# A change to a kernel

A Trainium2 kernel in Tile. Each change is traced through the code before it is run; then its result is given, and at the end why.

## The inputs

From the reference program:

~~~python
D_MODEL = 1024
BATCH = 1
SEQ = 512
DEPTH = 1
HEAD_DIM = 64
D_RWKV = D_MODEL // 2
RWKV_HEADS = D_RWKV // HEAD_DIM
DECAY_LORA = 64
ICL_LORA = 64
GATE_LORA = 128
RWKV_GN_EPS = 64e-5
D_MOBA = D_MODEL // 2
MOBA_HEADS = D_MOBA // HEAD_DIM
MOBA_BLOCK = 256
MOBA_TOPK = 3
MOBA_Q_CHUNK = 32
D_SSM = D_MODEL // 2
SSM_GROUP = 16
SSM_GROUPS = D_SSM // SSM_GROUP
SSM_STATE = 64
N_BRANCHES = 3
N_EXPERT_GROUPS = 4
EXPERTS_PER_GROUP = 8
N_EXPERTS = N_EXPERT_GROUPS * EXPERTS_PER_GROUP
EXPERT_TOPK = 2
D_EXPERT = D_MODEL // 4
MOE_BLOCK = 512
LN_EPS = 1e-5
DEEPNORM_ALPHA = (2 * DEPTH) ** 0.25
DEEPNORM_BETA = (8 * DEPTH) ** -0.25
NEG_INF = -1e30
RWKV_COLS = 3 * D_RWKV + DECAY_LORA + ICL_LORA + GATE_LORA
MOBA_COLS = 3 * D_MOBA
OFF_MOBA = RWKV_COLS
OFF_SSM = OFF_MOBA + MOBA_COLS
OFF_GATE = OFF_SSM + D_SSM
D_IN_PROJ = OFF_GATE + N_BRANCHES * D_MODEL
kernel_name = 'hybrid_rwkv7_moba_s5_hmoe_deepnorm'
~~~

The reference program's inputs, by name, type and shape:

~~~text
x: float32 [1, 512, 1024]
w_in: float32 [1, 1024, 6912]
rwkv_mu: float32 [1, 1792]
rwkv_w0: float32 [1, 512]
rwkv_w2: float32 [1, 64, 512]
rwkv_a0: float32 [1, 512]
rwkv_a2: float32 [1, 64, 512]
rwkv_g2: float32 [1, 128, 512]
rwkv_k_k: float32 [1, 512]
rwkv_k_a: float32 [1, 512]
rwkv_r_k: float32 [1, 8, 64]
rwkv_ln_w: float32 [1, 512]
rwkv_ln_b: float32 [1, 512]
ssm_a_re: float32 [1, 32, 64]
ssm_a_im: float32 [1, 32, 64]
ssm_b_re: float32 [1, 32, 64, 16]
ssm_b_im: float32 [1, 32, 64, 16]
ssm_c_re: float32 [1, 32, 16, 64]
ssm_c_im: float32 [1, 32, 16, 64]
ssm_d: float32 [1, 512]
ssm_log_dt: float32 [1, 32]
ssm_glu_w: float32 [1, 512, 1024]
ssm_glu_b: float32 [1, 1024]
w_up_rwkv: float32 [1, 512, 1024]
w_up_moba: float32 [1, 512, 1024]
w_up_ssm: float32 [1, 512, 1024]
gate_b: float32 [1, 3072]
w_out: float32 [1, 1024, 1024]
ln1_w: float32 [1, 1024]
ln1_b: float32 [1, 1024]
router_group_w: float32 [1, 1024, 4]
router_group_b: float32 [1, 4]
router_expert_w: float32 [1, 1024, 32]
router_expert_b: float32 [1, 32]
expert_w_gate: float32 [1, 32, 1024, 256]
expert_w_up: float32 [1, 32, 1024, 256]
expert_w_down: float32 [1, 32, 256, 1024]
ln2_w: float32 [1, 1024]
ln2_b: float32 [1, 1024]
~~~

## The kernel

This version passes the check below. Parts that the changes do not touch are left out, as marked.

~~~python
import math
from contextlib import ExitStack, contextmanager
import numpy as np
import concourse.bass as bass
import concourse.tile as tile
from concourse import mybir
from concourse.masks import make_identity
F32 = mybir.dt.float32
F32R = mybir.dt.float32r
BF16 = mybir.dt.bfloat16
I32 = mybir.dt.int32
AF = mybir.ActivationFunctionType
OP = mybir.AluOpType
AX = mybir.AxisListType
PSUM = bass.MemoryType.PSUM
DRAM = bass.MemoryType.DRAM
P = 128
T = 512
D = 1024
KD = D // P
NT = T // P
# ... lines 22 to 25 left out
ALPHA = 2.0 ** 0.25
NE = 32
NP = NE // 2
CAP = 64
NOV = 16
NCOL = NE + NOV
# ... lines 32 to 49 left out
COS_C = _fit(lambda r: np.cos(r), 9)
# ... lines 51 to 75 left out
VCOL = {}
# ... lines 77 to 84 left out
def lay_out(I):
# ... lines 86 to 88 left out
    o["xT"] = x.T.reshape(KD, P, T).transpose(1, 0, 2)
# ... lines 90 to 92 left out
    o["wt"] = np.stack([w[:, :, cols[c:c + P]].transpose(1, 0, 2) for _, c in TILES])
    o["wv"] = w[:, :, COL_V:COL_V + 512].reshape(KD, P, 4, P)
    v = np.zeros((P, NV), np.float32)
    def put(nm, a):
        a = a.reshape(-1, P).T
# ... lines 98 to 116 left out
    up = np.stack([f["w_up_" + n] for n in ("rwkv", "moba", "ssm")])
    o["up"] = up.reshape(3, 4, P, 8, P).transpose(0, 3, 2, 1, 4)
# ... lines 119 to 125 left out
    dn = f["expert_w_down"].reshape(NE, 2, P, D).transpose(0, 2, 1, 3).reshape(NE, P, 2 * D)
    o["ex"] = np.concatenate([gu, dn], 2)
    return {k: np.ascontiguousarray(a) for k, a in o.items()}
class PE:
    def __init__(self, eng):
        self.eng, self.t = eng, 0.0
    def matmul(self, out, lhsT, rhs, **kw):
        n = 1
        for d in rhs.shape[1:]:
            n *= d
        passes = 4 if lhsT.dtype == F32 else 1
        self.t += max(n * passes, 64) / 2400
        return self.eng.matmul(out, lhsT=lhsT, rhs=rhs, **kw)
    def transpose(self, out, x, ident):
        self.t += 2 * P / 2400
        return self.eng.transpose(out, x, ident)
class Trunk:
# ... lines 143 to 146 left out
        live = [[self.pe.t, s] for s in streams]
# ... lines 148 to 160 left out
    def pool(self, name, side="left", **kw):
        kw.setdefault("bufs", 1)
        kw.setdefault("reuse_waits", "tile")
        return self.tc.tile_pool(name=name, side=side, **kw)
    def build(self):
        tc = self.tc
        with ExitStack() as ctx:
            e = ctx.enter_context
            self.ps = [e(tc.tile_pool(name="ps", bufs=5, space=PSUM)), None]
            self.nb = 0
            self.scr = e(tc.tile_pool(name="scr", bufs=1, space=DRAM))
            self.const = e(self.pool("const"))
            self.consts()
            self.yd = {br: self.scr.tile([4, P, T], F32, name="yd" + br) for br in "BC"}
            with tc.manual_schedule(engines={mybir.EngineType.PE}):
                with ExitStack() as cx:
# ... lines 177 to 180 left out
                    with self.banks(3), self.pool("ybc") as yp, self.pool("gate", "right") as self.gp, \
                            self.pool("ssm", "right") as self.sp, self.pool("attn", "right") as self.ap:
# ... lines 183 to 185 left out
                    with tc.tile_pool(name="psi", bufs=1, space=PSUM) as self.pi, \
                            self.pool("yx", "right") as yx, self.pool("rw", "right") as self.rp:
                        self.yf["A"] = yx.tile([P, 4, T], F32, name="yfA")
# ... lines 189 to 193 left out
                    self.we0 = e(self.pool("we0", "right"))
                    self.kp = e(self.pool("keep", "right"))
                    rt = ExitStack()
                    self.rt = rt.enter_context(self.pool("route", "right"))
                    with self.pool("lnr", "right") as self.lp:
                        self.route_consts()
                        begun = self.out_proj()
                self.we1 = e(self.pool("we1"))
# ... lines 202 to 211 stand in the diff
                next(g)
            except StopIteration as e:
                return e.value
    @contextmanager
    def banks(self, n):
        with self.tc.tile_pool(name="ps2", bufs=n, space=PSUM) as self.ps[1]:
            yield
        self.ps[1] = None
    def bank(self, shape=(P, 512)):
        self.nb = (self.nb + 1) % 8
        pool = self.ps[1] if self.ps[1] and self.nb % 3 == 2 else self.ps[0]
        return pool.tile(list(shape), F32, name="bank", tag="bank")
# ... lines 224 to 226 left out
    def consts(self):
        nc, cp = self.nc, self.const
        self.ident = cp.tile([P, P], F32, name="ident")
        make_identity(nc, self.ident)
# ... lines 231 to 242 left out
    def split(self, src, hi, lo, scale=None, eng=None):
        nc = self.nc
        h = hi.bitcast(F32)
        if scale is None:
            nc.scalar.activation(hi, src, AF.Copy)
            (eng or nc.gpsimd).tensor_tensor(lo, src, h, op=OP.subtract)
        else:
            nc.scalar.activation(hi, src, AF.Copy, scale=scale)
            nc.vector.scalar_tensor_tensor(lo, src, scale, h, op0=OP.mult, op1=OP.subtract)
    def load_x(self, pool):
        nc, xp = self.nc, self.xp
        self.xhi = xp.tile([P, KD, T], F32R, name="xhi", tag="xhi")
        self.xlo = xp.tile([P, KD, T], F32R, name="xlo", tag="xlo")
        self.xh, self.xl = ([t[:, k] for k in range(KD)] for t in (self.xhi, self.xlo))
        for k in range(KD):
            r = pool.tile([P, T], F32, name="xraw", tag="y", bufs=4) if k < 4 else self.ap.tile([P, T], F32, name="xraw", tag="s", bufs=AHEAD + 1)
            with self.tc.high_priority():
                nc.sync.dma_start(r, self.a["xT"][:, k])
                self.split(r, self.xhi[:, k], self.xlo[:, k], eng=nc.vector)
    def weights(self, src, pool=None, bufs=3):
        nc = self.nc
        with self.tc.high_priority():
            raw = self.w.tile([P, 4, P], F32, name="raw", tag="raw", bufs=3)
            nc.sync.dma_start(raw, src)
# ... lines 267 to 270 left out
    def mm3(self, ps, w, xh, xl, k0, first, last, fine=False):
        hi, lo = w
        for i in range(4):
            k = k0 + i
            self.pe.matmul(ps, lhsT=hi[:, i], rhs=xh[k], start=(first and i == 0), stop=False)
            self.pe.matmul(ps, lhsT=hi[:, i], rhs=xl[k], start=False, stop=False)
            self.pe.matmul(ps, lhsT=lo[:, i], rhs=xh[k], start=False, stop=(last and i == 3))
# ... lines 278 to 280 left out
        ps = self.bank()
# ... lines 282 to 285 left out
    def up(self, src, y, fine=False):
        ps = self.bank()
        yield from self.mm3(ps, self.weights(src), y[0], y[1], 0, True, True, fine)
        return ps
    def group_norm(self, Y):
# ... lines 291 to 299 left out
        v.tensor_tensor(Yf, Yf, mv[:, :, 0:1].to_broadcast([P, n, C]), op=OP.subtract)
        v.tensor_tensor(Yf, Yf, rs.unsqueeze(2).to_broadcast([P, n, C]), op=OP.mult)
        return Y
    def rsqrt(self, pool, x, eps, n):
# ... lines 304 to 308 left out
        nc.vector.tensor_scalar(t.bitcast(I32), xe.bitcast(I32), 1, None, op0=OP.logical_shift_right)
        nc.vector.tensor_scalar(y.bitcast(I32), t.bitcast(I32), -1, 0x5F3759DF - (2 ** 31 if n == 1 else 0), op0=OP.mult, op1=OP.add)
# ... lines 311 to 313 left out
        for _ in range(3) if n > 1 else ():
# ... lines 315 to 318 left out
    def rwkv_setup(self):
# ... lines 320 to 328 left out
        self.cstart = rp.tile([P, T], F32, name="cstart")
# ... lines 330 to 344 left out
        ps = yield from self.proj(nm)
# ... lines 346 to 348 left out
        nc.scalar.activation(z, ps, AF.Copy, scale=self.mu1[:, i:i + 1])
# ... lines 350 to 444 left out
    def rwkv_mid(self, hf):
# ... lines 446 to 464 left out
        for c2 in range(NC // 2):
            ps = self.bank((P, 2, 2, P))
            pva = self.bank((P, 2, 2, P))
            cs = slice(2 * c2, 2 * c2 + 2)
# ... lines 469 to 474 left out
            for ci in range(2):
                src = pva[64 * ci:64 * ci + 64].rearrange("p k q (r t) -> p k (q r) t", r=2)
# ... lines 477 to 532 left out
    def rwkv_chain(self, hf):
# ... lines 534 to 556 left out
        for c4 in range(NC // 4):
# ... lines 558 to 561 left out
            cs = slice(4 * c4, 4 * c4 + 4)
            v.tensor_tensor(N[:, cs], pn, pc[:, :, cs].rearrange("p q c -> p c q").unsqueeze(3).to_broadcast([P, 4, 2, C]), op=OP.mult)
            yield 0.0
        for c2 in range(NC // 2):
            pm = self.bank((P, 2, 2, P))
            cs = slice(2 * c2, 2 * c2 + 2)
# ... lines 568 to 586 left out
        for c in range(1, NC - 1):
            ps = self.bank((P, 2, C))
            Sn = rp.tile([P, 2, C], F32, name=f"S{c + 1}")
            for q in range(2):
                pe.matmul(ps[:, q], lhsT=M[q][:, c], rhs=S[c][:, q], start=True, stop=True)
                v.scalar_tensor_tensor(Sn[:, q], ps[:, q], pc[:, q, c:c + 1], N[:, c, q], op0=OP.mult, op1=OP.add)
                if q == 0:
                    S.append(Sn)
# ... lines 595 to 606 left out
    def rwkv_post(self, hf):
# ... lines 608 to 611 left out
        for q in range(2):
            pr = 2 * hf + q
            pt, pg = self.bank((P, NT, P)), self.bank()
            for tt in range(NT):
                pe.transpose(pt[:, tt], yn[:, tt, q].rearrange("p r i -> p (r i)"), self.ident)
            pe.matmul(pg, lhsT=self.g2[:, pr * P:(pr + 1) * P], rhs=self.xg, start=True, stop=True)
            y = self.yf["A"][:, pr]
            t = rp.tile([P, T], F32, name="yt", tag="yt")
            v.tensor_scalar(t, pt.rearrange("p t c -> p (t c)"), self.v("ln_w", pr), self.v("ln_b", pr), op0=OP.mult, op1=OP.add)
# ... lines 621 to 623 left out
    def attn_setup(self):
        nc, ap = self.nc, self.ap
        W = T + P * 3
        self.dist = dist = ap.tile([P, W], F32, name="dist")
        di = dist.bitcast(I32)
        nc.gpsimd.iota(di, pattern=[[-1, W]], base=W - T, channel_multiplier=1)
        nc.gpsimd.tensor_copy(dist, di)
        nc.gpsimd.affine_select(out=dist, in_=dist, pattern=[[-1, W]], compare_op=OP.is_ge, fill=1e33, base=W - T, channel_multiplier=1)
    def all_values(self):
        ps = [self.bank() for _ in range(NT)]
# ... lines 634 to 640 left out
        for tt in range(NT):
            self.nc.scalar.activation(vt[:, tt], ps[tt], AF.Copy)
        return vt
    def qk(self, j):
        nc, sc = self.nc, HEAD ** -0.5
        new = lambda nm, bufs: self.ap.tile([P, T], F32R, name=nm, tag=nm, bufs=bufs)
        hs = slice(0, 64), slice(64, P)
        ps = yield from self.proj(f"mq{j}")
        q = [new(f"q{i}", 2) for i in range(2)]
        with self.tc.high_priority():
            for i in range(2):
                nc.scalar.activation(q[i][hs[i]], ps[hs[i]], AF.Copy, scale=sc)
            for i in range(2):
                nc.vector.scalar_tensor_tensor(q[i][hs[1 - i]], ps[hs[i]], sc, q[i][hs[i]].bitcast(F32), op0=OP.mult, op1=OP.subtract)
        ps = yield from self.proj(f"mk{j}")
        k, kl = [new(f"k{i}", 1) for i in range(2)], new("kl", 1)
        with self.tc.high_priority():
# ... lines 658 to 660 left out
            for i in range(2):
                nc.vector.tensor_tensor(kl[hs[i]], ps[hs[i]], k[i][hs[i]].bitcast(F32), op=OP.subtract)
        return q, (k, kl)
    def scores(self, q, k, j, par, qt):
# ... lines 665 to 667 left out
        ps = self.bank()
# ... lines 669 to 671 left out
        s = ap.tile([P, T], F32, name="s", tag="s", bufs=AHEAD + 1)
# ... lines 673 to 675 left out
        v.tensor_reduce(st[:, 0:1], s[:, :n], axis=AX.X, op=OP.max, negate=True)
        self.nc.scalar.activation(s[:, :n], s[:, :n], AF.Exp, bias=st[:, 0:1], accum_out=st[:, 1:2])
        v.reciprocal(st[:, 2:3], st[:, 1:2])
        self.nc.scalar.activation(s[:, :n], s[:, :n], AF.Copy, scale=st[:, 2:3])
        return s
    def turned(self, s, pt, qt):
        pt4 = self.bank((P, 4, P))
        for kt in range(qt + 1):
            self.pe.transpose(pt4[:, kt], s[:, kt * P:(kt + 1) * P], self.ident)
        for kt in range(qt + 1):
            o = (qt - kt) * P
            if kt % 2 == 0:
                self.nc.scalar.activation(pt[kt][:, o:o + P], pt4[:, kt], AF.Copy)
            else:
                self.nc.vector.tensor_copy(pt[kt][:, o:o + P], pt4[:, kt])
    def values(self, j, vt, PT):
# ... lines 692 to 695 left out
                               start=(kt == 0), stop=(kt == NT - 1))
        y = self.yp.tile([P, T], F32, name="yB", tag="y", bufs=4)
        self.nc.scalar.activation(y, po, AF.Copy)
        self.nc.sync.dma_start(self.yd["B"][j], y)
        self.dbg("yB", j, y)
# ... lines 701 to 706 stand in the diff
        late, done = [], []
        for j in range(4):
            q, k = got
            more = self.qk(j + 1) if j < 3 else None
            PT = [[ap.tile([P, T - kt * P], F32, name=f"PT{kt}", tag=f"PT{kt}_{par}") for kt in range(NT)] for par in range(2)]
            for i in range(8):
                qt, par = divmod(i, 2)
                sc = self.scores(q, k, j, par, qt)
                late.append((self.turned, (sc, PT[par], qt)))
                yield from self.late(late, AHEAD)
                for _ in range(1 if more and i % 2 else 0):
# ... lines 718 to 720 left out
                        got, more = e.value, None
                        break
                yield (0.0 if more else 1.0)
            late.append((self.values, (j, vt, PT)))
            if more:
# ... lines 726 to 731 stand in the diff
            f(*a)
            yield 1.0
    def horner(self, pool, eng, z, cs, last, name):
        n = z.shape[-1]
        acc = pool.tile([P, n], F32, name=name)
        eng.tensor_scalar(acc, z, float(cs[-1]), None, op0=OP.mult)
        for c in cs[-2:0:-1]:
            eng.scalar_tensor_tensor(acc, acc, float(c), z, op0=OP.add, op1=OP.mult)
        if last is None:
            eng.tensor_scalar(acc, acc, float(cs[0]), None, op0=OP.add)
        else:
            eng.scalar_tensor_tensor(acc, acc, float(cs[0]), last, op0=OP.add, op1=OP.mult)
        return acc
    def exp_exact(self, pool, eng, x, name):
# ... lines 746 to 749 left out
        ki = pool.tile([P, n], I32, name=name + "i")
        eng.tensor_scalar(xc, x, -88.5, 89.0, op0=OP.max, op1=OP.min)
        eng.tensor_scalar(k, xc, 1.0 / math.log(2.0), MAGIC, op0=OP.mult, op1=OP.add)
        eng.tensor_scalar(k, k, MAGIC, None, op0=OP.subtract)
# ... lines 754 to 761 left out
    def cmul(self, eng, outr, outi, ar, ai, br, bi, t1, t2):
        eng.tensor_tensor(t1, ar, br, op=OP.mult)
        eng.tensor_tensor(t2, ai, bi, op=OP.mult)
        eng.tensor_tensor(t1, t1, t2, op=OP.subtract)
# ... lines 766 to 769 left out
    def ssm_setup(self):
# ... lines 771 to 776 left out
        new = lambda nm, *s, dt=F32: sp.tile([P, *s], dt, name=nm, tag=nm)
# ... lines 778 to 787 left out
        eng.tensor_scalar(k, k, MAGIC, None, op0=OP.subtract)
# ... lines 789 to 793 left out
        cs = self.horner(sp, eng, z, COS_C, None, "cs")
        t1, t2 = new("ct1", 4, 16), new("ct2", 4, 16)
        def powers(nm, first):
# ... lines 797 to 799 left out
            first(L)
            for n in (1, 2, 4):
                b = [L[:, i, n:n + 1].to_broadcast([P, n, 16]) for i in range(2)]
# ... lines 803 to 805 left out
        def first_l(L):
            eng.tensor_tensor(L[:, 0, 1], mag, cs, op=OP.mult)
# ... lines 808 to 816 left out
        tt = lambda o, a, b, op: eng.tensor_tensor(o, a, b, op=op)
# ... lines 818 to 820 left out
        nc.vector.reciprocal(den, den)
        eng.tensor_scalar(nr, lr, 1.0, None, op0=OP.subtract)
# ... lines 823 to 828 left out
        tt(s1, s1, s2, OP.subtract)
        tt(c_i, s1, den, OP.mult)
        bbr, bbi, w1, w2 = (new(n, 16, 16) for n in ("bbr", "bbi", "bw1", "bw2"))
        bc = lambda x: x.unsqueeze(2).to_broadcast([P, 16, 16])
# ... lines 833 to 839 left out
    def ssm(self):
# ... lines 841 to 843 left out
        for b in range(2):
            U.append((yield from self.ssm_u(b)))
# ... lines 846 to 873 left out
    def ssm_in(self, b):
        gs = slice(8 * b, 8 * b + 8)
# ... lines 876 to 879 left out
    def ssm_out(self, b):
        gs = slice(8 * b, 8 * b + 8)
# ... lines 882 to 920 left out
    def ssm_toeplitz(self, b, Z):
        nc, eng = self.nc, self.nc.gpsimd
        gs = slice(8 * b, 8 * b + 8)
# ... lines 924 to 933 left out
        pt = self.bank((P, 2, P))
# ... lines 935 to 956 left out
    def ssm_step(self, b, x, out, add, n, k):
        v, M = self.nc.vector, self.M8
        gs = slice(8 * b, 8 * b + 8)
# ... lines 960 to 965 left out
        v.tensor_tensor(out, a, add, op=OP.add)
# ... lines 967 to 983 left out
    def ssm_y(self, b, U, HB, Tz, O):
        nc, sp, v, pe = self.nc, self.sp, self.nc.vector, self.pe
        act = nc.scalar.activation
        ps = [self.bank((P, 4, 8, 16)) for _ in range(2)]
# ... lines 988 to 1001 left out
        pt = []
# ... lines 1003 to 1008 left out
            t = sp.tile([P, 8, C], F32, name="yt", tag="yt")
# ... lines 1010 to 1019 left out
    def ssm_glu(self):
# ... lines 1021 to 1027 left out
        for j in range(4):
            pa = yield from self.up(self.a["glu"][j, :, 0], yh)
            pb = yield from self.up(self.a["glu"][j, :, 1], yh)
            th = sp.tile([P, T], F32, name="gth", tag="yb")
# ... lines 1032 to 1038 left out
    def gates(self):
        self.sg = {}
        for b in (2, 1, 0):
            for d in range(8):
                sg = self.sg[b, d] = self.scr.tile([P, T], F32, name=f"sg{b}{d}")
                pg = yield from self.proj(f"g{d}_{b}", True)
                th = self.gp.tile([P, T], F32, name="th", tag="th", bufs=3)
                self.nc.scalar.activation(th, pg, AF.Tanh, bias=self.v("gate_b", 3 * d + b, True), scale=0.5)
                self.nc.sync.dma_start(sg, th)
    def filling(self):
# ... lines 1049 to 1052 left out
        for b in (2, 1):
            for d in range(8):
                th = yield from self.gated(b, d)
# ... lines 1056 to 1059 left out
    def merge_parts(self):
        new = lambda nm, tag, n=1, **kw: self.rp.tile([P, n, T], F32R, name=nm, tag=tag, **kw)
# ... lines 1062 to 1065 left out
        for b, br in ((2, "C"), (1, "B")):
            for j in range(4):
                yf = self.rp.tile([P, T], F32, name="yf", tag="zxwa")
                self.nc.sync.dma_start(yf, self.yd[br][j])
                self.split(yf, self.parts[b][0][j], self.parts[b][1][j])
    def z_parts(self):
        new = lambda nm, tag, **kw: self.rp.tile([P, T], F32R, name=nm, tag=tag, **kw)
        return [new("yhi", t) for t in ("zk0", "zk1", "zr0", "zr1")], [new("ylo", f"zv{j % 2}", bufs=2) for j in range(4)]
    def gated(self, b, d):
        th = self.gp.tile([P, T], F32, name="th", tag="th", bufs=3)
        self.nc.sync.dma_start(th, self.sg[b, d])
        pu = yield from self.up(self.a["up"][b, d], self.parts[b], True)
        self.nc.vector.scalar_tensor_tensor(th, th, 1.0, pu, op0=OP.add, op1=OP.mult)
        return th
    def merge_last(self):
# ... lines 1081 to 1084 left out
        self.mhl = mh, ml = [self.xp.tile([P, KD, T], F32R, name="m" + t, tag=t) for t in ("xhi", "xlo")]
        for d in range(8):
            th = self.whole(self.gated(0, d))
            self.nc.vector.tensor_tensor(th, th, self.sums[d], op=OP.add)
            self.split(th, mh[:, d], ml[:, d], scale=0.5)
    def norm_stats(self, pool, st, eps=1e-5, root=False):
# ... lines 1091 to 1093 left out
        if root:
            y, t, xe = (pool.tile([P, 1], F32, name="rs" + n, tag="rs" + n, bufs=2) for n in "xyt")
            v.tensor_scalar(xe, mv[:, 1:2], eps, -0.5, op0=OP.add, op1=OP.mult)
            v.reciprocal(t, xe)
# ... lines 1098 to 1102 left out
    def ln_vectors(self, pool, i, **kw):
        t = pool.tile([P, 2, D], F32, name="lnv", **kw)
        for j in range(2):
            self.nc.sync.dma_start(t[:, j], self.a["ln"][2 * i + j:2 * i + j + 1].to_broadcast([P, D]))
        return t
    def out_proj(self):
# ... lines 1109 to 1111 left out
        self.x1d = self.scr.tile([T, D], F32, name="x1d")
        self.x1 = x1 = [self.kp.tile([P, D], F32, name=f"x1{tt}") for tt in range(NT)]
        for tt in range(NT):
            nc.sync.dma_start(x1[tt], self.a["x"][tt * P:(tt + 1) * P])
# ... lines 1116 to 1124 left out
        def residual(n, tt, ps):
            o = x1[tt][:, n * 512:(n + 1) * 512]
            v.scalar_tensor_tensor(o, o, ALPHA, ps, op0=OP.mult, op1=OP.add)
        acc = [self.bank() for _ in range(NT)]
# ... lines 1129 to 1132 left out
        for tt in range(NT):
            residual(0, tt, acc[tt])
            st.append(lp.tile([P, 2, 6], F32, name="lst", tag="lst", bufs=NT))
            v.bn_stats(st[tt][:, 0], x1[tt][:, :512])
# ... lines 1137 to 1139 left out
        def stats(tt):
            v.bn_stats(st[tt][:, 1], x1[tt][:, 512:])
            return self.norm_stats(lp, st[tt])
        def norm(tt, mean, rs):
            r = x1[tt]
# ... lines 1145 to 1150 left out
            else:
                v.scalar_tensor_tensor(r, r, mean, lnv[:, 0], op0=OP.subtract, op1=OP.mult)
                v.scalar_tensor_tensor(r, r, rs, lnv[:, 1], op0=OP.mult, op1=OP.add)
            nc.gpsimd.dma_start(self.x1d[tt * P:(tt + 1) * P], r)
        for tt in range(NT):
            ps = self.bank()
            for k in range(KD):
                mm(ps, tt, k, ks[k], *w[k])
                if tt and k == 2:
                    xT = self.rows_T(x1[tt - 1])
                    norm(tt - 1, *ms)
                if tt and k == 5:
                    self.logits(tt - 1, xT, *ms)
# ... lines 1164 to 1166 left out
            if tt == NT - 1:
                sel = self.rt.tile([P, 2, 4, CAP], F32, name="sel0", tag="hr")
                self.select(sel, 0, 0)
            residual(1, tt, ps)
            ms = stats(tt)
        xT = self.rows_T(x1[tt], nc.vector)
        begun = [self.bank((P, 2, 256)) for _ in range(4)]
        for b in range(4):
            self.gather_mm(begun[b], b, sel, 0)
        self.logits(tt, xT, *ms)
# ... lines 1177 to 1183 stand in the diff
        self.ranks(tt)
        return begun
    def route_consts(self):
        nc, g = self.nc, self.nc.gpsimd
        tmp = lambda nm, *s, dt=F32: self.lp.tile([P, *s], dt, name=nm)
        new = lambda nm, *s, dt=F32: self.rt.tile([P, *s], dt, name=nm)
        keep = lambda nm, *s, dt=F32: self.kp.tile([P, *s], dt, name=nm)
# ... lines 1191 to 1195 left out
        nc.sync.dma_start(self.rc[:, 1], self.a["rb"].to_broadcast([P, 36]))
        col = lambda nm: self.vec[:, VCOL[nm]:VCOL[nm] + KD].unsqueeze(2).to_broadcast([P, KD, 36])
        g.tensor_tensor(self.rw, raw, col("ln1_w"), op=OP.mult)
        g.tensor_tensor(self.rwb, raw, col("ln1_b"), op=OP.mult)
        ioi = tmp("ioi", 64, dt=I32)
        self.io = new("io", 64)
        g.iota(ioi, pattern=[[1, 64]], base=0, channel_multiplier=0)
        g.tensor_copy(self.io, ioi)
        self.io1 = keep("io1", 64)
# ... lines 1205 to 1209 left out
        g.affine_select(out=self.tri, in_=self.tri, pattern=[[1, P]], compare_op=OP.is_gt, fill=0.0, base=0, channel_multiplier=-1)
        self.one = new("one", P, dt=BF16)
        g.memset(self.one, 1.0)
        vi = tmp("vi", NT, 2, dt=I32)
        g.iota(vi, pattern=[[2 * P, NT], [1, 2]], base=-EMPTY, channel_multiplier=2)
# ... lines 1215 to 1219 left out
        for nm in ("o1", "o2"):
            setattr(self, nm, new(nm, NT, 4, 8))
        for nm in ("m1", "m2", "og"):
            setattr(self, nm, new(nm, NT, 4))
        self.gm = new("gm", NT)
# ... lines 1225 to 1230 stand in the diff
    def route_sums(self):
        v, one, s = self.nc.vector, self.o1.rearrange("p t g e -> p (t g e)"), self.o2.rearrange("p t g e -> p (t g e)")[:, :72]
        self.nc.gpsimd.memset(one, 1.0)
        for i, w in enumerate((self.rw, self.rwb)):
            v.tensor_reduce(s[:, 36 * i:36 * i + 36], w.rearrange("p k c -> p c k"), axis=AX.X, op=OP.add)
        ps = self.bank()
# ... lines 1237 to 1239 left out
    def rows_T(self, r, eng=None):
        xT = self.lp.tile([P, KD, P], F32, name="x1T", tag="x1T")
        for b in range(2):
            ps = self.bank((P, 4, P))
            for j in range(4):
                self.pe.transpose(ps[:, j], r[:, (4 * b + j) * P:(4 * b + j + 1) * P], self.ident)
            if b and eng:
                eng.tensor_copy(xT[:, 4:], ps)
            else:
                self.nc.scalar.activation(xT[:, 4 * b:4 * b + 4], ps, AF.Copy)
        return xT
    def logits(self, tt, xT, mean, rs):
        v = self.nc.vector
        pl = self.bank()
        for k in range(KD):
            self.pe.matmul(pl[:, :36], lhsT=xT[:, k], rhs=self.rw[:, k], start=(k == 0), stop=(k == KD - 1))
# ... lines 1256 to 1258 left out
    def choose(self, tt):
        v = self.nc.vector
        new = lambda nm, *s: self.rt.tile([P, *s], F32, name=nm, tag=nm)
        def first_max(x, m, o, nm):
            sh = list(x.shape[1:])
            bc = lambda y: (y.unsqueeze(2) if len(sh) == 2 else y).to_broadcast([P, *sh])
            eq, c = new(nm + "e", *sh), new(nm + "c", *(sh[:-1] or [1]))
            d = self.dn[:, :sh[-1]]
            if len(sh) == 2:
                d = d.unsqueeze(1)
            v.tensor_reduce(m, x, axis=AX.X, op=OP.max)
            v.tensor_tensor(eq, x, bc(m), op=OP.is_equal)
            v.tensor_tensor(eq, eq, d.to_broadcast([P, *sh]), op=OP.mult)
            v.tensor_reduce(c, eq, axis=AX.X, op=OP.max)
            v.tensor_tensor(o, eq, bc(c), op=OP.is_equal)
        el = self.lg[:, tt, 4:].rearrange("p (g e) -> p g e", g=4)
        o1, o2, og = self.o1[:, tt], self.o2[:, tt], self.og[:, tt]
        first_max(el, self.m1[:, tt], o1, "a")
        first_max(self.lg[:, tt, :4], self.gm[:, tt:tt + 1], og, "g")
        e2 = new("e2", 4, 8)
        v.scalar_tensor_tensor(e2, o1, -1e30, el, op0=OP.mult, op1=OP.add)
        first_max(e2, self.m2[:, tt], o2, "a")
        ogb = og.unsqueeze(2).to_broadcast([P, 4, 8])
# ... lines 1282 to 1289 left out
    def slots(self):
        nc, v, pool = self.nc, self.nc.vector, self.rt
        io, w12 = self.io, self.w12
        Of = [o.rearrange("p t g e -> p t (g e)") for o in (self.o1, self.o2)]
        gl, gm, m1, m2, og = self.lg[:, :, :4], self.gm, self.m1, self.m2, self.og
        new = lambda nm, *s, dt=F32: pool.tile([P, *s], dt, name=nm)
        cnt = self.bank()[:, :NE]
        for t2 in range(NT):
# ... lines 1298 to 1303 stand in the diff
            v.tensor_scalar(t7, cnt, 64.0 * m + 0.5, None, op0=OP.is_gt)
            v.tensor_tensor(nob, nob, t7, op=OP.add)
        oend = new("oend", NE)
        v.tensor_tensor_scan(oend, self.onef, nob, 0.0, OP.mult, OP.add)
        b0, b1 = new("b0", NE), new("b1", NE)
        v.tensor_scalar(b0, io[:, :NE], float(CAP), None, op0=OP.mult)
        v.tensor_tensor(b1, oend, nob, op=OP.subtract)
        v.tensor_scalar(b1, b1, 64.0, float(NE * CAP - 64), op0=OP.mult, op1=OP.add)
        v.tensor_tensor(b1, b1, b0, op=OP.subtract)
        sl = new("sl", NT, NE)
        v.tensor_scalar(sl, rk, 63.5, None, op0=OP.is_gt)
        v.tensor_tensor(sl, sl, b1[:, None, :].to_broadcast([P, NT, NE]), op=OP.mult)
        v.tensor_tensor(sl, sl, rk, op=OP.add)
        v.tensor_tensor(sl, sl, b0[:, None, :].to_broadcast([P, NT, NE]), op=OP.add)
        sp, sf, si, ci = new("sp", NT, NE), new("sf", NT, 2), new("si", NT, 2, dt=I32), new("ci", 2, NT, 2, dt=I32)
        for i in range(2):
            v.tensor_tensor(sp, sl, Of[i], op=OP.mult)
            v.tensor_reduce(sf[:, :, i], sp, axis=AX.X, op=OP.add)
        v.tensor_copy(si, sf)
# ... lines 1323 to 1325 left out
        v.tensor_copy(cf, ci)
        le, ov = pool.tile([P, NOV, NE], F32, name="le", tag="hr"), new("ov", NOV + 1)
        v.tensor_tensor(le, oend[:, None, :].to_broadcast([P, NOV, NE]), io[:, :NOV].unsqueeze(2).to_broadcast([P, NOV, NE]), op=OP.is_le)
        v.tensor_reduce(ov[:, 1:], le, axis=AX.X, op=OP.add)
# ... lines 1330 to 1365 stand in the diff
        self.nc.vector.tensor_tensor(sel, self.io1[:, None, None, :].to_broadcast([P, n, 4, CAP]),
                                     self.rk1[:, t0:t0 + n, 4 * q:4 * q + 4].unsqueeze(3).to_broadcast([P, n, 4, CAP]), op=OP.is_equal)
    def gather_mm(self, ps, b, sel, t0):
        n = sel.shape[1]
        for i in range(2):
            ds = slice((2 * b + i) * P, (2 * b + i + 1) * P)
            for tt in range(t0, t0 + n):
                rhs = sel[:, tt - t0].rearrange("p e c -> p (e c)")
                self.pe.matmul(ps[:, i], lhsT=self.x1[tt][:, ds], rhs=rhs, start=(tt + i == 0), stop=(tt + i == NT))
# ... lines 1375 to 1381 stand in the diff
            self.gather_mm(begun[b], b, sel, NT - 1)
            self.nc.scalar.activation(xT[0][:, 2 * b:2 * b + 2], begun[b][:, :, :P], AF.Copy)
            self.nc.vector.tensor_copy(xT[1][:, 2 * b:2 * b + 2], begun[b][:, :, P:])
        return xT
    def fetch(self, col):
        self.nc.gpsimd.indirect_dma_start(out=self.xg, out_offset=None, in_=self.x1d, in_offset=bass.IndirectOffsetOnAxis(ap=self.src[:, col:col + 1], axis=0),
                                          bounds_check=T - 1, oob_is_err=False)
    def turn(self):
        xT = self.ep.tile([P, KD, P], F32, name="xgT", tag="xgT", bufs=2)
        for b in range(2):
            ps = self.bank((P, 4, P))
            for j in range(4):
                self.pe.transpose(ps[:, j], self.xg[:, (4 * b + j) * P:(4 * b + j + 1) * P], self.ident)
            if b == 0:
                self.nc.scalar.activation(xT[:, :4], ps, AF.Copy)
# ... lines 1397 to 1421 stand in the diff
            for k in range(2):
                for r in range(2):
                    pp = slice(64 * r, 64 * r + 64)
                    o = k * D + c * 512
                    self.pe.matmul(py[pp], lhsT=hT[:, k, pp], rhs=w[r][:, o:o + 512], start=(k == 0), stop=(k == 1))
            if c == 0:
# ... lines 1428 to 1433 stand in the diff
            self.tc.declare_no_dep(d.ins, e, reason="every slot has its own row")
        if col < NP:
            self.scattered.append(d.ins)
    def slot(self, i, part, shape=None, dt=F32):
        i %= NW[part]
        pool = self.we0 if i < NW0[part] else self.we1
        return pool.tile([P, *(shape or ((KD * 512, 2 * D)[part],))], dt, name="we", tag=f"we{i}_{part}")
    def expert_weights(self, p, part, rs=(0, 1)):
        lo, n = ((0, 2), (KD * 512, 1))[part]
        w = []
        for r in rs:
            t = self.slot(2 * p + r, part)
            for j in range(n):
                o = 2048 * j
                self.nc.sync.dma_start(t[:, o:o + 2048], self.a["ex"][2 * p + r, :, lo + o:lo + o + 2048])
# ... lines 1449 to 1475 stand in the diff
        with ExitStack() as ctx:
            for m in range(NOV // 2):
                ctx.enter_context(tc.If(nov > 2 * m))
                w = []
                for r in range(2):
# ... lines 1481 to 1515 stand in the diff
            if not last:
# ... lines 1517 to 1523 stand in the diff
                    nc.scalar.activation(o, r[tt][c], AF.Identity, scale=rs, bias=nm)
                    v.tensor_tensor(o, o, lnv[:, 0, cs], op=OP.mult)
# ... lines 1526 to 1532 stand in the diff
    import concourse.bacc as bacc
    from concourse.bass_utils import run_bass_kernel_spmd
    nc = bacc.Bacc("TRN2", target_bir_lowering=False, num_devices=1)
    arrays, a = {}, {}
# ... lines 1537 to 1539 left out
    a["out"] = nc.dram_tensor("out", (T, D), F32, kind="ExternalOutput").ap()
# ... lines 1541 to 1543 left out
    return r.results[0]["out"].reshape(1, T, D)
~~~

## The check

Each version is built for the chip and then run in the instruction-level simulator with its race detector on. The run must end, and the outputs must be finite and agree with the reference within bounds. A version can fail by a data race, a semaphore race, a deadlock, NaN or inf, wrong values, a read of memory that it has not written, or a refusal by the build. The simulator fills memory that was never written with NaN and refuses most reads of bytes that still belong to an earlier tile. Tile gives a tile its slot at its first write; tiles of one tag take their slots in the order in which the code first writes them, while other ready work may be reordered; a deadlock over slots is found when the kernel is built.

## Change 1, to the kernel above

~~~diff
--- before.py
+++ after.py
@@ -202,10 +202,11 @@
                 self.ep = e(self.pool("exp"))
                 xT = self.first_gather(begun)
                 table = self.slots()
-                self.experts(xT, table)
+                late = self.experts(xT, table)
                 rt.close()
+            self.fp = e(self.pool("fin", "right"))
             self.more_blocks()
-            self.combine()
+            self.combine(*late)
     def whole(self, g):
         while True:
             try:
@@ -701,6 +702,7 @@
     def attention(self):
         self.attn_setup()
         ap = self.ap
+        self.ybuf = self.scr.tile([2 * T, D], F32, name="ybuf")
         vt = self.all_values()
         got = yield from self.qk(0)
         yield 5.0
@@ -726,6 +728,10 @@
                 got = yield from more
             yield 5.0
         yield from self.late(late, 0)
+        z = ap.tile([P, D], F32, name="zero")
+        self.nc.gpsimd.memset(z, 0.0)
+        for i in range(2 * NT):
+            self.nc.sync.dma_start(self.ybuf[i * P:(i + 1) * P], z)
     def late(self, late, n):
         while len(late) > n:
             f, a = late.pop(0)
@@ -1177,7 +1183,7 @@
         self.choose(tt)
         norm(tt, *ms)
         self.ranks(tt - 1)
-        sel = self.rt.tile([P, 1, 4, CAP], F32, name="sel1")
+        sel = self.rt.tile([P, 1, 4, CAP], F32, name="sel1", tag="sel1")
         self.select(sel, 0, tt - 1)
         for b in range(4):
             self.gather_mm(begun[b], b, sel, tt - 1)
@@ -1225,6 +1231,7 @@
         self.Ob = new("Ob", NT, NE, dt=BF16)
         self.rk1 = keep("rk1", NT, NE)
         self.w12 = keep("w12", NT, 2)
+        self.wsl = keep("wsl", NCOL // 2)
         self.dst = keep("dst", NCOL // 2, dt=I32)
         self.src = keep("src", NCOL // 2, dt=I32)
         self.ov = keep("ovi", NOV + 1, dt=I32)
@@ -1298,6 +1305,21 @@
             self.pe.matmul(cnt, lhsT=self.one, rhs=self.Ob[:, t2], start=(t2 == 0), stop=(t2 == NT - 1))
         rk = new("rk", NT, NE)
         v.tensor_scalar(rk, self.rk1, -1.0, None, op0=OP.add)
+        ge, gs = new("ge", NT, 4), new("gs", NT)
+        v.tensor_tensor(ge, gl, gm.unsqueeze(2).to_broadcast([P, NT, 4]), op=OP.subtract)
+        nc.scalar.activation(ge, ge, AF.Exp)
+        v.tensor_reduce(gs, ge, axis=AX.X, op=OP.add)
+        v.reciprocal(gs, gs)
+        p2, dd = new("p2", NT), new("dd", NT)
+        md = new("md", NT, 4)
+        v.tensor_tensor(md, m2, m1, op=OP.subtract)
+        v.tensor_tensor(md, md, og, op=OP.mult)
+        v.tensor_reduce(p2, md, axis=AX.X, op=OP.add)
+        nc.scalar.activation(p2, p2, AF.Exp)
+        v.tensor_scalar(dd, p2, 1.0, None, op0=OP.add)
+        v.reciprocal(dd, dd)
+        v.tensor_tensor(w12[:, :, 0], gs, dd, op=OP.mult)
+        v.tensor_tensor(w12[:, :, 1], w12[:, :, 0], p2, op=OP.mult)
         nob, t7 = new("nob", NE), new("t7", NE)
         v.tensor_scalar(nob, cnt, 64.5, None, op0=OP.is_gt)
         for m in range(2, 8):
@@ -1330,36 +1352,24 @@
         v.tensor_scalar(ov[:, 1:], ov[:, 1:], float(NE - 1), None, op0=OP.min)
         v.tensor_copy(ov[:, 0:1], oend[:, NE - 1:])
         v.tensor_copy(self.ov, ov)
-        hc = new("hc", NT, 2, NCOL)
+        hc, hw = new("hc", NT, 2, NCOL), new("hw", NT, 2, NCOL)
         hr = pool.tile([P, NT, 2, CAP], F32, name="hr", tag="hr")
         for tt in range(NT):
             v.tensor_tensor(hc[:, tt], cf[:, 0, tt].unsqueeze(2).to_broadcast([P, 2, NCOL]), io[:, None, :NCOL].to_broadcast([P, 2, NCOL]), op=OP.is_equal)
+            v.tensor_tensor(hw[:, tt], hc[:, tt], w12[:, tt].unsqueeze(2).to_broadcast([P, 2, NCOL]), op=OP.mult)
             v.tensor_tensor(hc[:, tt], hc[:, tt], self.vf[:, tt].unsqueeze(2).to_broadcast([P, 2, NCOL]), op=OP.mult)
             v.tensor_tensor(hr[:, tt], cf[:, 1, tt].unsqueeze(2).to_broadcast([P, 2, CAP]), io[:, None, :CAP].to_broadcast([P, 2, CAP]), op=OP.is_equal)
         def table():
-            pt = self.bank()
-            for r in range(2):
-                for i in range(8):
-                    self.pe.matmul(pt[64 * r:64 * r + 64, :NCOL // 2], lhsT=hr[:, i // 2, i % 2], rhs=hc[:, i // 2, i % 2, r::2], start=(i == 0), stop=(i == 7))
+            pt, pw = self.bank(), self.bank()
+            for h, ps in ((hw, pw), (hc, pt)):
+                for r in range(2):
+                    for i in range(8):
+                        self.pe.matmul(ps[64 * r:64 * r + 64, :NCOL // 2], lhsT=hr[:, i // 2, i % 2], rhs=h[:, i // 2, i % 2, r::2], start=(i == 0), stop=(i == 7))
+            v.tensor_scalar(self.wsl, pw[:, :NCOL // 2], 0.5 / ALPHA, None, op0=OP.mult)
             tf = new("tf", NCOL // 2)
             v.tensor_scalar(tf, pt[:, :NCOL // 2], float(EMPTY), None, op0=OP.add)
             v.tensor_copy(self.dst, tf)
             v.tensor_scalar(self.src, self.dst, 1, None, op0=OP.logical_shift_right)
-        ge, gs = new("ge", NT, 4), new("gs", NT)
-        v.tensor_tensor(ge, gl, gm.unsqueeze(2).to_broadcast([P, NT, 4]), op=OP.subtract)
-        nc.scalar.activation(ge, ge, AF.Exp)
-        v.tensor_reduce(gs, ge, axis=AX.X, op=OP.add)
-        v.reciprocal(gs, gs)
-        p2, dd = new("p2", NT), new("dd", NT)
-        md = new("md", NT, 4)
-        v.tensor_tensor(md, m2, m1, op=OP.subtract)
-        v.tensor_tensor(md, md, og, op=OP.mult)
-        v.tensor_reduce(p2, md, axis=AX.X, op=OP.add)
-        nc.scalar.activation(p2, p2, AF.Exp)
-        v.tensor_scalar(dd, p2, 1.0, None, op0=OP.add)
-        v.reciprocal(dd, dd)
-        v.tensor_tensor(w12[:, :, 0], gs, dd, op=OP.mult)
-        v.tensor_tensor(w12[:, :, 1], w12[:, :, 0], p2, op=OP.mult)
         return table
     def select(self, sel, q, t0):
         n = sel.shape[1]
@@ -1375,7 +1385,7 @@
     def first_gather(self, begun):
         self.xg = self.ep.tile([P, D], F32, name="xg")
         self.nc.gpsimd.memset(self.xg, 0.0)
-        sel = self.rt.tile([P, 1, 4, CAP], F32, name="sel2")
+        sel = self.rt.tile([P, 1, 4, CAP], F32, name="sel2", tag="sel1")
         xT = [self.ep.tile([P, KD, P], F32, name="xgT", tag="xgT", bufs=2) for _ in range(2)]
         self.select(sel, 0, NT - 1)
         for b in range(4):
@@ -1397,25 +1407,29 @@
             else:
                 self.nc.vector.tensor_copy(xT[:, 4:], ps)
         return xT
-    def hidden(self, xT, w):
-        nc, v, ep = self.nc, self.nc.vector, self.ep
+    def first(self, xT, w):
         ph = self.bank()
         for k in range(KD):
             for r in range(2):
                 pp = slice(64 * r, 64 * r + 64)
                 self.pe.matmul(ph[pp], lhsT=xT[:, k, pp], rhs=w[r][:, k * 512:(k + 1) * 512], start=(k == 0), stop=(k == KD - 1))
+        return ph
+    def hidden(self, ph, col):
+        nc, v, ep = self.nc, self.nc.vector, self.ep
         th = ep.tile([P, 256], F32, name="eth", tag="eth", bufs=2)
         nc.scalar.activation(th, ph[:, :256], AF.Tanh, scale=0.5)
         v.scalar_tensor_tensor(th, th, 1.0, ph[:, :256], op0=OP.add, op1=OP.mult)
-        v.scalar_tensor_tensor(th, th, 0.5, ph[:, 256:], op0=OP.mult, op1=OP.mult)
+        v.scalar_tensor_tensor(th, th, self.wsl[:, col:col + 1], ph[:, 256:], op0=OP.mult, op1=OP.mult)
         return th
-    def outputs(self, col, th, w):
+    def second(self, th, w, between=None):
         nc, v, ep = self.nc, self.nc.vector, self.ep
         pt = self.bank((P, 2, P))
         for j in range(2):
             self.pe.transpose(pt[:, j], th[:, j * P:(j + 1) * P], self.ident)
         hT = ep.tile([P, 2, P], F32, name="hT", tag="hT", bufs=2)
         nc.scalar.activation(hT, pt, AF.Copy)
+        if between:
+            between()
         y = w[1][:, :D]
         for c in range(2):
             py = self.bank()
@@ -1428,6 +1442,10 @@
                 nc.scalar.activation(y[:, :512], py, AF.Copy)
             else:
                 v.tensor_copy(y[:, 512:], py)
+        return y
+    def outputs(self, col, th, w):
+        nc = self.nc
+        y = self.second(th, w)
         d = nc.gpsimd.indirect_dma_start(out=self.ybuf, out_offset=bass.IndirectOffsetOnAxis(ap=self.dst[:, col:col + 1], axis=0), in_=y, in_offset=None,
                                          bounds_check=2 * T - 1, oob_is_err=False)
         for e in self.scattered:
@@ -1449,27 +1467,31 @@
             w.append(t)
         return w
     def experts(self, xT, table):
-        self.ybuf, self.scattered = self.scr.tile([2 * T, D], F32, name="ybuf"), []
+        self.scattered = []
         late, more = None, []
-        for p in range(NP + 1):
-            if p < NP:
-                w = self.expert_weights(p, 0)
-            if late:
+        for p in range(NP):
+            if p == NP - 1:
+                down = self.expert_weights(p - 1, 1)
+            w = self.expert_weights(p, 0)
+            if 0 < p < NP - 1:
                 down, more = more + self.expert_weights(p - 1, 1, (0, 1)[len(more):]), []
             if p == 1:
                 more = self.expert_weights(1, 1, (0,))
-            if p < NP:
-                th = self.hidden(xT.pop(0), w)
+            if p == NP - 1:
+                last = self.expert_weights(p, 1)
+                self.outputs(p - 1, late, down)
+            ph = self.first(xT.pop(0), w)
             if p == 0:
                 table()
                 self.fetch(2)
+            th = self.hidden(ph, p)
             if 0 < p < NP - 1:
                 xT.append(self.turn())
                 if p < NP - 2:
                     self.fetch(p + 2)
-            if p:
                 self.outputs(p - 1, late, down)
             late = th
+        return late, last
     def more_blocks(self):
         nc, tc = self.nc, self.tc
         nov = nc.values_load(self.ov[0:1, 0:1], min_val=0, max_val=NOV)
@@ -1481,35 +1503,42 @@
                     i = 1 + 2 * m + r
                     e = nc.values_load(self.ov[0:1, i:i + 1], engines=[mybir.EngineType.SP], min_val=0, max_val=NE - 1)
                     row = self.a["ex"][bass.ds(e, 1)].rearrange("o p f -> (o p) f")
-                    w.append([self.slot(r, part) for part in range(2)])
+                    w.append([self.slot(2 * (NP - 3) + r, part) for part in range(2)])
                     nc.sync.dma_start(w[r][0], row[:, :KD * 512])
                     nc.sync.dma_start(w[r][1], row[:, KD * 512:])
                 up, down = zip(*w)
                 col = NP + m
                 self.fetch(col)
                 xT = self.turn()
-                self.outputs(col, self.hidden(xT, up), down)
-    def combine(self):
-        nc, v, g, pe = self.nc, self.nc.vector, self.nc.gpsimd, self.pe
+                self.outputs(col, self.hidden(self.first(xT, up), col), down)
+    def combine(self, th, down):
+        nc, v, g, pe, fp = self.nc, self.nc.vector, self.nc.gpsimd, self.pe, self.fp
         lnv = self.ln_vectors(self.we1, 1, tag="we3_1")
-        dg = self.slot(2, 1, (NT, 2, P))
-        for tt in range(NT):
-            for i in range(2):
-                v.tensor_scalar(dg[:, tt, i], self.ident, self.w12[:, tt, i:i + 1], 1.0 / ALPHA, op0=OP.mult, op1=OP.mult)
+        ti, hot, sf = fp.tile([P, T], I32, name="ti"), fp.tile([P, T], F32, name="hot"), fp.tile([P, 1], F32, name="srcf")
+        g.iota(ti, pattern=[[1, T]], base=0, channel_multiplier=0)
+        g.tensor_copy(hot, ti)
+        v.tensor_copy(sf, self.src[:, NP - 1:NP])
+        v.tensor_scalar(hot, hot, sf, None, op0=OP.is_equal)
         yv = self.ybuf.rearrange("(n k) d -> n k d", k=2)
         halves = [slice(512 * c, 512 * c + 512) for c in range(2)]
-        r = []
+        yt = []
         for tt in range(NT):
-            r.append([self.bank() for _ in range(2)])
+            yt.append(self.slot((4, 5, 6, 0)[tt], 0, (2, D)))
+            nc.sync.dma_start(yt[tt], yv[tt * P:(tt + 1) * P])
+            for i in range(2):
+                v.tensor_tensor(self.x1[tt], self.x1[tt], yt[tt][:, i], op=OP.add)
+        r = [[] for _ in range(NT)]
+        def rows(tt):
             for c, cs in enumerate(halves):
+                r[tt].append(self.bank())
                 pe.matmul(r[tt][c], lhsT=self.ident, rhs=self.x1[tt][:, cs], start=True, stop=False)
+        y = self.second(th, down)
         for tt in range(NT):
-            yt = self.slot((4, 5, 6, 0)[tt], 0, (2, D))
+            rows(tt)
+        for tt in range(NT):
             st = self.ep.tile([P, 2, 6], F32, name="lst", tag="lst", bufs=2)
             for c, cs in enumerate(halves):
-                nc.sync.dma_start(yt[:, :, cs], yv[tt * P:(tt + 1) * P, :, cs])
-                for i in range(2):
-                    pe.matmul(r[tt][c], lhsT=dg[:, tt, i], rhs=yt[:, i, cs], start=False, stop=(i == 1))
+                pe.matmul(r[tt][c], lhsT=hot[:, tt * P:(tt + 1) * P], rhs=y[:, cs], start=False, stop=True)
                 v.bn_stats(st[:, c], r[tt][c])
             mean, rs = self.norm_stats(self.ep, st, 1e-5 / ALPHA ** 2, True)
             last = tt == NT - 1
@@ -1517,7 +1546,7 @@
                 nm = self.ep.tile([P, 1], F32, name="nm", tag="nm", bufs=2)
                 v.scalar_tensor_tensor(nm, mean, -1.0, rs, op0=OP.mult, op1=OP.mult)
             for c, cs in enumerate(halves):
-                o = yt[:, 0, cs]
+                o = yt[tt][:, 0, cs]
                 if last:
                     v.scalar_tensor_tensor(o, r[tt][c], mean, lnv[:, 0, cs], op0=OP.subtract, op1=OP.mult)
                 else:
@@ -1526,7 +1555,7 @@
                     g.tensor_tensor(o, o, lnv[:, 1, cs], op=OP.add)
                     nc.sync.dma_start(self.a["out"][tt * P:(tt + 1) * P, cs], o)
             for c, cs in enumerate(halves) if last else ():
-                o = yt[:, 0, cs]
+                o = yt[tt][:, 0, cs]
                 v.scalar_tensor_tensor(o, o, rs, lnv[:, 1, cs], op0=OP.mult, op1=OP.add)
                 nc.sync.dma_start(self.a["out"][tt * P:(tt + 1) * P, cs], o)
 def kernel(**inputs):
~~~

### Trace

1. Hunks in order.
- `build`: `experts` returns `late`; new pool `fin` (`self.fp`) opens after `rt.close()`; `combine(*late)`.
- `attention`: `ybuf` [1024, 1024] f32 in DRAM is allocated here; tile `zero` [128, 1024] is memset and stored 8 times.
- `sel1`, `sel2` share tag `sel1`.
- New `wsl` [128, 24] in `keep`.
- `slots`: the `w12` block moves up; new `hw` [128, 4, 2, 48]; `table` takes a second bank `pw` and writes `wsl`.
- `hidden` splits into `first` and `hidden` (reads `wsl`); `outputs` splits into `second` and the scatter.
- `experts`: 16 trips; pair 15 is not scattered; returns `late, last`.
- `more_blocks`: slots `26 + r` instead of `r`.
- `combine`: `dg` removed; `ti`, `hot`, `srcf`; `ybuf` rows added into `x1`; `second` runs before `rows`; one `hot` matmul per bank.

2. Zero fill. `i` = 0..7 covers rows 0..1023, all of `ybuf`. It is needed: rows routed to pair 15 now get no scatter, and `combine` reads every row. The scatter drops a dependency only for `e in self.scattered`, which starts as `[]` in `experts` and holds scatters alone, so each keeps its tracked order after the fills. `zero` costs 4 KiB a partition in `attn`; the total cannot be formed.

3. Tag `sel1`, one slot, both shapes [128, 1, 4, 64]. `sel1` is read by `gather_mm(..., tt - 1)` in `out_proj`; `sel2` is written later in `first_gather`. Its write waits on matmuls issued earlier, which need nothing from `sel2`. No cycle.

4. `w12` and `wsl`. `w12` is now written before `hw[:, tt]` reads it; its inputs `lg`, `gm`, `m1`, `m2`, `og` come from `logits` and `choose` in `out_proj`. `hw` is formed before `hc` is multiplied by `vf`, so it is one-hot times weight. `pw`: `r = 0` writes partitions 0..63, `r = 1` 64..127, each group with `start=(i == 0)`; the Trainium skill, "PSUM — Partial Sum Buffer", states groups in different quadrants of a bank are independent. Is `wsl` read too early? At `p == 0`, `table()` precedes `self.hidden(ph, p)`. Columns: 0..15, and 16..23 in `more_blocks`, all below 24.

5. Scale. Old: `th * 0.5`, then `w12 / ALPHA` through `dg`. New: `wsl = w * 0.5 / ALPHA` per slot row. The down projection is linear per row, so `y` carries the same factor. Empty slots get 0 times a finite value, `xg` being memset.

6. `experts` by hand, NP = 16.
- p = 0: up(0), first, table, fetch(2), hidden(0).
- p = 1: up(1), down = experts 0, 1 (`more` empty), `more` = down of expert 2, turn, fetch(3), outputs(0).
- p = 2: down = [expert 2, expert 3], outputs(1).
- p = 14: down(13), turn (pair 15, fetched at p = 13), no fetch, outputs(13).
- p = 15: down(14) = experts 28, 29; up(15); `last` = experts 30, 31; outputs(14); first; hidden(15).
`xT` starts with 2 and gains 14: 16 pops. `eth` has 2 buffers: th14 is read before th15 is written.

7. Down slots. `NW` and `NW0` are left out. Printed tags give bounds only: `we3_1` in `we1`, `slot(6, 0)`. At p = 15 tiles 28, 29, 30, 31 are live together. If 30 or 31 shared a slot with 28 or 29, its load would wait for `outputs(14)`, which precedes `first` and needs only loads issued earlier; no cycle either way.

8. Do later tiles take the slots of `last` before `second` reads them? `more_blocks` uses down indices 26, 27, and `lnv` takes `we3_1` before `second`. For modulus 4 or 5, index 26 collides with 30 or 31; for 7, 31 mod 7 = 3 collides with `lnv`, though `lnv` is read only after `second`. For 6: `last` is slots 0, 1; `more_blocks` 2, 3; `lnv` 3; all disjoint, which fits the move from `r`. The value is not printed, so no fault is shown.

9. Tiles across the `If` blocks. `th` (pair 15) holds one `eth` slot from `experts` to `combine`. Inside each block `hidden` takes one `eth` tile, written and read within the block, so one free slot of two serves if allocation draws on free slots. `hT` and `xgT` have no live holder. The Trainium skill does not say how a tag with a live tile behaves across a conditional block; this is the open risk, a slot deadlock at build.

10. `hot`. `ti[s, t] = t`; `hot[s, t] = (t == src[s, 15])`, `srcf` f32. Empty slots have `dst = EMPTY`, whose `src` must exceed `bounds_check=T - 1` for `fetch` to skip, so no match. GpSimd touches SBUF only. The matmul gives `out[t] = sum_s hot[s, t] y[s]`; a token with both experts 30 and 31 sums two rows. Overflowed tokens of those experts go through `more_blocks` and `ybuf`. Both operands are f32, 512 columns.

11. `x1` update. `x1 += yt[:, 0]; x1 += yt[:, 1]`, on the vector engine in SBUF. `yt` tags 4, 5, 6, 0 of part 0 are now live together; they are distinct given index 6 exists, and up weights are finished by then. `yt` reads wait on fills and scatters as tracked reads of `ybuf`. `x1d` was stored earlier. The identity matmul carries `x1` plus the expert terms; `eps / ALPHA**2` is unchanged.

12. Banks in `combine`. `second` takes `pt` and two `py`, each copied out; `rows` then takes 8 banks held until the norm. The old code also held 8, and the pool split depends on `nb`. With `ps[1]` open, `nb` 2 and 5 pick it, and any 8 consecutive calls give 6 and 2, whatever the start, so the extra `pw` shifts nothing. Against `bufs=5`, the sixth tile of `ps[0]` waits for `r[0][0]`. In the old code all 8 identity matmuls likewise preceded the first accumulate, outside `manual_schedule`, so PE work can be reordered: the `hot` matmuls of `tt = 0` depend on `r[0]`, `hot` and `y` only. `second` comes first in code order, so its banks are written before `rows` takes any, and release needs only its own copies. No cycle.

13. In `second`, `y = w[1][:, :D]` overwrites weights: `y[:, :512]` is written after c = 0 read columns 0..511 and 1024..1535; c = 1 reads 512..1023 and 1536..2047. Disjoint. Each `r[tt][c]` owns a bank, so `start=True` clears no other group.

14. Space. `hw` adds 1536 B and `sel2` frees 1024 B in `route`; `fin` needs about 4 KiB after `route` closes.

15. Weighing. No printed line gives a certain fault. Possible: a slot deadlock across the `If` blocks (steps 8, 9), then lack of space. The riskiest new access is the read of unscattered `ybuf` rows, closed by `self.nc.sync.dma_start(self.ybuf[i * P:(i + 1) * P], z)`. A pass is forecast, with moderate confidence.

Verdict before the run: it passes the check (chance of passing: 62 in 100).

### Result

The version deadlocked.

~~~text
DeadlockException: Deadlock detected!
Tile eth_8068 (needed by I-8006, BassTileConditionalBlock from kernel.py::1498) is waiting for a slot of tag 'eth' (without tag= or offset=, a tile's tag is its name) of pool 'exp' (bufs=2); only 1 of that tag's slots is held (by eth_7983), but this control-flow block can't start until as many are free as its body uses.
If the tiles on a line above must be live at the same time, raise bufs= for their tag or give some of them another tag.
  line 1570, in kernel: with tile.TileContext(nc) as tc:
~~~

## Trying a fix

Step 9 names it: pair 15's `th`, likely eth_7983, holds one of the 2 `eth` slots, while the outermost `If` needs as many free as its nested bodies use. `hidden` must put the held tile outside that tag; `slot(1, 0)` adds no space.

~~~diff
--- before.py
+++ after.py
@@ -1417,5 +1417,5 @@
     def hidden(self, ph, col):
         nc, v, ep = self.nc, self.nc.vector, self.ep
-        th = ep.tile([P, 256], F32, name="eth", tag="eth", bufs=2)
+        th = self.slot(1, 0, (256,)) if col == NP - 1 else ep.tile([P, 256], F32, name="eth", tag="eth", bufs=2)
         nc.scalar.activation(th, ph[:, :256], AF.Tanh, scale=0.5)
         v.scalar_tensor_tensor(th, th, 1.0, ph[:, :256], op0=OP.add, op1=OP.mult)
~~~

Both `eth` slots are then free once `outputs(14)` has read its tile. `combine` takes part 0 slots 4, 5, 6 and 0, never 1, and likely moduli of 7, 8 or 9 keep experts 26 and 27 off slot 1 as well. Pair 15's `th` waits only for an up weight already used. No space is added. What remains is a possible clash of the unprinted down modulus with `last`, or a fault hidden until now. Chance of passing: 83 in 100.

The patched version passed the check.

The run confirms that `eth` no longer blocks the build and that no further fault shows; the patched version was not run on a chip. The patch cures the fault: pair 15's tile leaves the tag and change 1 is kept whole. That slot 1 of part 0 is clear of the blocks rests on the left-out `NW`, at which the try guessed; only the pass supports it. The "must" of the try is too strong: the message also offers a larger `bufs` for the tag. A third `eth` slot was not tested.

## Why change 1 failed

The deciding rule is in the message: this control-flow block can't start until as many `eth` slots are free as its body uses. The held tile could not be released first, since `second` in `combine` writes `bank` and `hT` tiles, whose tags the blocks write earlier in code order. Before the change, `range(NP + 1)` let `experts` run `outputs` for pair 15 ahead of the blocks, so no `eth` tile crossed them.

On a chip. The build stops while the instructions are being ordered, so no program exists and nothing reaches a chip.

The trace in hindsight. Step 9 found the right tile and tag but miscounted: "Inside each block `hidden` takes one `eth` tile, written and read within the block, so one free slot of two serves". It treated the blocks as sequential without checking when each closes. The printed `with ExitStack() as ctx:` encloses the loop over `range(NOV // 2)`, so no `tc.If` exits before the loop ends, and the outer body contains 8 `eth` tiles against one free slot. The step also did not ask whether `second` could run before the blocks.

Step 15 then ranked this as merely possible: "No printed line gives a certain fault." Its other deadlock suspicion, the down slots of step 8, stands unchanged in the patched version and did not fail there. The counts in steps 6, 13 and 14 hold. Step 8 is wrong in its wording for modulus 6: it lists slots 2, 3 for `more_blocks` and 3 for `lnv` and calls them "all disjoint", but those two share slot 3 (27 mod 6 = 3). Only `last` is disjoint from both, which is what its argument needed.

To carry over. When a change keeps a tile alive across a `tc.If`, count the tiles of its tag in the whole body, nested blocks included (`enter_context` in a loop nests them). Compare the slots they use with `bufs` minus the slots held from outside.
